# A change to a kernel

A Trainium2 kernel in raw Bass. Each change is traced through the code before it is run; then its result is given, and at the end why.

## The inputs

From the reference program:

~~~python
D_MODEL = 1024
BATCH = 1
SEQ = 256
DEPTH = 2
HEAD_DIM = 64
N_Q_HEADS = 8
N_KV_HEADS = 2
GQA_GROUP = N_Q_HEADS // N_KV_HEADS
ATTN_WIDTH = N_Q_HEADS * HEAD_DIM
KV_WIDTH = N_KV_HEADS * HEAD_DIM
QKV_COLS = ATTN_WIDTH + 2 * KV_WIDTH
CONV_WIDTH = D_MODEL - ATTN_WIDTH
IN_COLS = QKV_COLS + 3 * CONV_WIDTH
D_FF = 2752
BLOCK = 128
WINDOW = 128
N_BUCKETS = 32
MAX_DISTANCE = 128
GRID_W = 64
ROPE_THETA = 10000.0
SHORT_K = 3
HYENA_EMB = 33
HYENA_FILTER_WIDTH = 64
HYENA_MIN_DECAY = math.log(1e-2) / 0.3
HYENA_MAX_DECAY = math.log(1e-2) / 1.5
EPS = 1e-6
NEG_INF = -1e30
N_EVEN = (DEPTH + 1) // 2
N_ODD = DEPTH // 2
DEPTH_2 = 1
MEM_LEN = 256
LRU_WIDTH = 512
LRU_BLOCKS = 8
LRU_BLOCK = LRU_WIDTH // LRU_BLOCKS
CONV_WIDTH_2 = 4
LRU_C = 8.0
MLA_HEADS = 8
QK_NOPE = 64
QK_ROPE = 32
QK_HEAD = QK_NOPE + QK_ROPE
V_DIM = 64
Q_LORA = 256
KV_LORA = 128
MLA_WIDTH = MLA_HEADS * V_DIM
Q_BLOCK = 128
MIX_WIDTH = LRU_WIDTH + MLA_WIDTH
OFF_Y = LRU_WIDTH
MEM_HEADS = 4
def setup_inputs(seed=0):
    out = dict(first_inputs(seed))
    for name, value in second_inputs(seed + 1).items():
        if name != "x":
            out[name + "_2"] = value
    return out
def setup_inputs(seed=0):
    import zlib
    import numpy as np
    out = dict(_drawn_inputs(seed))
    spreads = {}
    factors = {'rel_table': 3.23,
     'norm_g': 3.282,
     'a_qk_g': 8.0,
     'a_sink': 8.0,
     'b_conv_b': 7.248,
     'c_qk_g': 8.0,
     'd_conv_b': 4.168,
     'd_f_b1': 4.389,
     'd_f_b2': 4.673,
     'd_f_b3': 3.906,
     'd_f_freq': 7.364,
     'lru_b_a_2': 64.0,
     'lru_b_i_2': 64.0,
     'q_a_norm_2': 2.679,
     'mla_q_norm_2': 3.827,
     'mla_k_norm_2': 2.885,
     'mem_attn_norm_2': 8.0,
     'mem_norm_2': 8.0,
     'mem_q_norm_2': 8.0,
     'mem_k_norm_2': 8.0,
     'ffn_conv_b_2': 64.0,
     'lru_conv_b_2': 3.65,
     'lru_out_norm_2': 4.334,
     'mla_out_norm_2': 4.944,
     'ffn_norm_2': 8.0}
    for name, (base, spread) in spreads.items():
        noise = np.random.default_rng([zlib.crc32(name.encode()), seed]).standard_normal(out[name].shape)
        drawn = base * np.exp(spread * noise) if base else spread * noise
        out[name] = __import__('jax').numpy.asarray(drawn.astype(out[name].dtype))
    for name, factor in factors.items():
        out[name] = (out[name] * factor).astype(out[name].dtype)
    return out
~~~

## The kernel

This version passes the check below. Parts that the changes do not touch are left out, as marked.

~~~python
import math
import numpy as np
import concourse.bass as bass
from concourse import mybir
ACT = mybir.ActivationFunctionType
ALU = mybir.AluOpType
AXX = mybir.AxisListType.X
F32 = mybir.dt.float32
F32R = mybir.dt.float32r
I32 = mybir.dt.int32
P = 128
S = 256
D = 1024
KD = D // P
HD = 64
NFF = 22
UNIT = 8 * P
# ... lines 18 to 21 left out
PARTS = 4
HEAD_MODS = 6
PADL, PADR = 3, 3
PW = S + PADL + PADR
NPROJ = 19
# ... lines 27 to 33 left out
    at, out = 0, {}
# ... lines 35 to 38 left out
PARAM, N_PARAM = columns([
# ... lines 40 to 46 left out
CONST, N_CONST = columns([
# ... lines 48 to 50 left out
FILTER, N_FILTER = columns([("z", S), ("w1", 64), ("w2", 64), ("w3", 64), ("w4", 1024), ("decay", 2 * 512)])
# ... lines 52 to 58 stand in the diff
    for f, (a, b, late) in enumerate([(HEAD_MODS, 20, 1), (22, 34, 1), (34, 46, 0), (46, 48, 2)]):
        n = b - a
        ffns[f] = {(k * (NFF - 1)) // n: a + k for k in range(n)}
        for c, i in ffns[f].items():
            for r in range(MOD_ROWS):
                h = 2 * c + late + r
                rows.setdefault((f, h // 2, h % 2), []).append((i, r))
# ... lines 66 to 72 stand in the diff
    items = [(("mod", i), ITEM) for i in range(HEAD_MODS)]
# ... lines 74 to 82 left out
    def proj(name, n):
        for k in range(0, n, 3):
            items.append(((name, k // 3), min(3, n - k) * UNIT))
            if name == "win0" and k + 3 in WIN_MODS:
                items.append((("mod", WIN_MODS[k + 3]), ITEM))
        units.extend(((name, j), (name, j // 3), UNIT * (j % 3)) for j in range(n))
# ... lines 89 to 102 left out
PLACE = {name: i for i, name in enumerate(WEIGHTS)}
# ... lines 104 to 111 stand in the diff
        return "pool"
    if name[0] in ("wout0", "wout1") and name[1] < 3:
# ... lines 114 to 122 left out
    def mark(self, family, *key, n=1):
        self.now[family] = self.now.get(family, 0) + n
        assert (family, key) not in self.found, (family, key)
        self.found[family, key] = self.now[family]
        return self.sem(family), n
    def at(self, family, *key):
        if self.known is not None:
            return self.sem(family), self.known[family, key]
        return self.sem(family), 1
def build(nc, stream, param_d, const_d, bias_d, filter_d, x_d, mem_d, pos_d, c_d, out_d, known):
    sig = Signals(nc, known)
    mark, at = sig.mark, sig.at
    def sb(name, cols, dt=F32):
        return nc.alloc_sbuf_tensor(name, [P, cols], dt)
    ring = sb("ring", RING * ITEM)
    WH = sb("WH", PARTS * UNIT, F32R)
    WL = sb("WL", PARTS * UNIT, F32R)
    par, con = sb("par", N_PARAM), sb("con", N_CONST)
    def chunks(name, n, dt=F32):
        return sb(name, n * S, dt)[:, :].rearrange("p (c t) -> p c t", t=S)
    X = chunks("X", KD)
    XH, XL = chunks("XH", KD, F32R), chunks("XL", KD, F32R)
    SQ = chunks("SQ", KD)
    kf_mix = sb("kf_mix", 2 * 2 * 512 + KD * S)[:, :]
    kf_flat, mix_flat = kf_mix[:, 0:2048], kf_mix[:, 2048:4096]
    KF = kf_flat.rearrange("p (a f c) -> p a f c", a=2, f=2)
    MIX = mix_flat.rearrange("p (c t) -> p c t", t=S)
    PR = sb("PR", NPROJ * PW)[:, :].rearrange("p (c t) -> p c t", t=PW)
    pr_flat = PR.rearrange("p c t -> p (c t)")
    scr = sb("scr", 2 * ITEM)
    knorm, cond = sb("knorm", 8), sb("cond", D)
    modv = sb("modv", 144)
    adav = sb("adav", 2 * 3 * 16)[:, :].rearrange("p (i k c) -> p i k c", k=2, c=8)
    SG, GH, GL = chunks("SG", 2), chunks("GH", 2, F32R), chunks("GL", 2, F32R)
    hstd, hrstd = sb("hstd", S), sb("hrstd", S)
    att = sb("att", ITEM)
    pr = att[:, 0:1024].rearrange("p (a q k) -> p a q k", a=2, q=2)
    pt = att[:, 1024:2048].rearrange("p (a k q) -> p a k q", a=2, k=2)
    V = att[:, 2048:3072].rearrange("p (t n) -> p t n", t=2)
    small = sb("small", 25)
    rates = sb("rates", 48)
    tmp = chunks("tmp", 2)
    G32 = tmp[:, 1, :]
    mrope = chunks("mrope", 2)
    rel_line_d = nc.dram_tensor("rel_line", [8, 512], F32)
    bank = [nc.alloc_psum_tensor(f"bank{b}", [P, 512], F32)[:, :] for b in range(8)]
    mod_slots = [scr[:, 0:ITEM], scr[:, ITEM:2 * ITEM], pr_flat[:, 0:ITEM], att[:, :], kf_mix[:, 0:ITEM],
                 ring[:, (RING - 1) * ITEM:RING * ITEM]]
    rel = scr[:, ITEM:2 * ITEM].rearrange("p (h m) -> p h m", m=384)
    sc = scr[:, 0:1024].rearrange("p (a q k) -> p a q k", a=2, q=2)
# ... lines 173 to 176 left out
    def prm(name, i=0, n=1, rows=P):
        a = PARAM[name][0] + i
        return par[0:rows, a:a + n]
# ... lines 180 to 182 left out
    def bst(name, rows=P):
# ... lines 184 to 190 left out
    def slot(name):
# ... lines 192 to 202 left out
        last = {}
# ... lines 204 to 221 left out
    def part(which, u, k, m=P):
        return which[:, (u % PARTS) * UNIT + k * m:(u % PARTS) * UNIT + (k + 1) * m]
# ... lines 224 to 233 left out
    body = slice(PADL, PADL + S)
# ... lines 235 to 262 left out
    HEADS = {
# ... lines 264 to 278 left out
    def gqa_head(h):
        lo = HD * (h % 2)
        return dict(q=PR[lo:lo + HD, h // 2, body], k=PR[lo:lo + HD, 4 + h // 4, body],
                    v=[V[:, t, HD * (h // 4):HD * (h // 4) + HD] for t in range(2)])
    def mla_head(h):
        return dict(q=q96[h], k=k96[h], v=[V[:, t, 64 * h:64 * h + 64] for t in range(2)])
# ... lines 285 to 309 stand in the diff
    X1 = scr4(0)
# ... lines 311 to 324 left out
    def first_unit(name):
        return UNIT_AT[name, 0]
# ... lines 327 to 330 left out
    def norm_parts(key):
        return lambda k: ("norm_high", key, k), lambda k: ("norm_low", key, k)
    def att_read(a, c):
        return ("mixed" if a == "m" else "low_att"), a, c
    ROPE_ORDER = {"c": (4, 0, 5, 1, 2, 3), "mq": range(8), "mk": range(8)}
    CONV_BANK = (3, 2, 0, 3)
    with nc.Block() as block:
        @block.sync
        def _(sp):
            sp.dma_start(par[:, :], param_d).then_inc(*mark("par_in", n=16))
            sp.dma_start(cond[:, :], c_d.partition_broadcast(P)).then_inc(*mark("c_in", n=16))
            sp.dma_start(con[:, 0:2 * P], const_d[:, 0:2 * P]).then_inc(*mark("ones_in", n=16))
            for name, n in ITEMS:
                if name[0] == "mod":
                    i = name[1]
# ... lines 346 to 351 stand in the diff
                            sp.wait_ge(*at("low_conv", l, 3))
                    sp.dma_start(mod_slots[k], stream[ITEM_AT[name], :, 0:n]).then_inc(sig.sem(f"mod_landed{k}"), 16)
                else:
                    i = PLACE[name]
                    if i == RING - 1:
                        sp.wait_ge(*at("mod_read", HEAD_MODS - 1))
# ... lines 358 to 362 left out
                if name == ("ffn", 0, 3):
                    sp.dma_start(con[:, 2 * P:N_CONST], const_d[:, 2 * P:N_CONST]).then_inc(*mark("con_in", n=16))
                if name == ("mod", 1):
                    sp.dma_start(X, x_d).then_inc(*mark("x_in", n=16))
                if name == ("ffn", 0, 2):
                    sp.wait_ge(*at("mod_read", 4))
                    sp.dma_start(kf_flat[0:32, 0:N_BIAS], bias_d).then_inc(*mark("bias_in", n=16))
                    sp.dma_start(posi, pos_d.partition_broadcast(P)).then_inc(*mark("pos_in", n=16))
# ... lines 371 to 378 stand in the diff
                if name == ("ffn", 2, 1):
                    sp.wait_ge(*at("mod_read", MODS_OF[2][0] - 1))
                    sp.dma_start(scr[:, 0:N_FILTER], filter_d).then_inc(*mark("filter_in", n=16))
                if name == ("wout2", 2):
                    sp.wait_ge(*at("lru_out", 3))
                    sp.dma_start(memt, mem_d).then_inc(*mark("mem_in", n=16))
            for m in range(KD):
                sp.wait_ge(*at("x_added", "ffn4", m))
# ... lines 387 to 389 left out
        def _(pe):
            reader = {}
            def take(b, *who):
                if b in reader:
                    pe.wait_ge(*at(*reader[b]))
                reader[b] = who
# ... lines 396 to 411 left out
            def norm_follows(k):
                def between(j):
                    if j == 2:
                        take(6, "stat_root", k)
                    norm_sum_chunk(k, j - 2)
                return between
# ... lines 418 to 499 left out
            def filter_step(c):
# ... lines 501 to 520 left out
                if 16 <= c < 20:
# ... lines 522 to 524 left out
                    for t in range(2):
# ... lines 526 to 561 stand in the diff
                r, n, o = N["rows"], len(N["src"]), N["base"]
                take(6, "head_root", k)
                pe.wait_ge(*at("head_squared", k))
                for j in range(n):
                    last = pe.matmul(bank[6][o:o + 16, 0:S], cst(N["ind"], 16 * j, 16, r), head_sq(k, j),
                                     start=(j == 0), stop=(j == n - 1))
                last.then_inc(*mark("head_sum", k))
            def head_spread(k):
                N = HEADS[k]
                r, o = N["rows"], N["base"]
                pe.wait_ge(*at("head_rstd", k))
                for j in range(len(N["src"])):
                    b = head_bank(k, j)
                    if j % 2 == 0:
                        take(N.get("bank", 4) + j // 2, "head_normed", k, j + 1)
                    a = CONST["indt"][0] + P * j
                    pe.matmul(b[0:r, (j % 2) * S:(j % 2 + 1) * S], con[o:o + 16, a:a + r], hrstd[o:o + 16, :],
                              start=True, stop=True).then_inc(*mark("head_spread", k, j))
            def rope(k):
                cos, sin, swap, r = ROPES[k]
                for i, j in enumerate(ROPE_ORDER[k]):
                    take(i % 4, "turned_sin", k, j)
# ... lines 584 to 590 stand in the diff
                    hd = A["heads"][h]
                    take(4 + h % 2, *(("scored", a, h) if A["sink"] else ("exped", a, h)))
                    for w in waits(h):
# ... lines 594 to 596 left out
                                         hd["k"], start=True, stop=True)
# ... lines 598 to 609 stand in the diff
                scores(1)
                for h in range(n):
# ... lines 612 to 614 left out
                    for t in range(2):
                        for u in range(2):
# ... lines 617 to 643 stand in the diff
                            pe.wait_ge(*at("z_ready"))
# ... lines 645 to 657 left out
                    def convolve(h):
                        if h == 0:
                            spectrum(1)
                        if 3 <= h < 7:
# ... lines 662 to 667 left out
                                                 cst("ci" if a2 == 0 else "si", f * S, S), start=(i == 0), stop=(i == 3))
# ... lines 669 to 675 stand in the diff
            w = slot(("lru", 0)).rearrange("p (d g c m) -> p d g c m", d=2, g=2, c=4)
            m = slot(("mla", 0))
# ... lines 678 to 747 left out
        def _(act):
            rstd_read, hstd_read = [], []
            sq_read, cursor = [], [0, 0]
            def split_to(last):
                while cursor[0] <= min(last, len(UNITS) - 1):
                    u = cursor[0]
                    act.wait_ge(*landed(UNITS[u][1]))
                    if u >= PARTS:
                        act.wait_ge(*at(*unit_used(u - PARTS)))
                    act.activation(part_all(WH, u), raw(u), ACT.Copy).then_inc(*mark("high", u))
                    cursor[0] += 1
            def load_table(func):
                act.activation(small[:, 24:25], prm("eps"), func).then_inc(*mark("table", cursor[1]))
                act.wait_ge(*at("table", cursor[1]))
                cursor[1] += 1
# ... lines 763 to 844 left out
            def filter_step(c):
# ... lines 846 to 861 left out
                if 17 <= c < 21:
                    a, f = (c - 17) // 2, (c - 17) % 2
                    act.wait_ge(*at("spectrum_sum", a, f))
                    act.activation(KF[:, a, f, :], bank[6 + f], ACT.Copy).then_inc(*mark("spectrum", a, f))
            def copies(name, dst, ahead=PARTS - 1, between=lambda j: None):
                n = PROJ[name]["n"]
                u0 = first_unit(name)
                split_to(u0)
                for j in range(n):
                    if j % 2 == 0:
                        act.wait_ge(*at("product", name, j))
# ... lines 873 to 878 stand in the diff
                for j in range(n - 1):
                    split_to(u0 + j + PARTS)
                    between(j)
            def splits_and_norm(name, n, k):
                load_table(ACT.Sqrt)
                begin_squares(k)
                per = KD // n
                waits = added(name)
                def between(j):
                    for c in range(per * (j - 1), per * j):
                        if c >= 0:
                            square(k, c, waits)
# ... lines 891 to 895 left out
            def head_squares(k, waits):
# ... lines 897 to 906 left out
            def head_root(k):
                o = HEADS[k]["base"]
                act.wait_ge(*at("head_sum", k))
                for w in hstd_read[-1:]:
                    act.wait_ge(*at(*w))
                hstd_read.append(("head_rstd", k))
                a = PARAM["eps"][0]
                act.activation(hstd[o:o + 16, :], bank[6][o:o + 16, 0:S], ACT.Sqrt, bias=par[o:o + 16, a:a + 1],
                               scale=1.0 / HEADS[k]["width"]).then_inc(*mark("head_root", k))
            def attention(a, between=lambda h: None):
                A = ATT[a]
                n = len(A["heads"])
                def exps(h):
# ... lines 920 to 925 left out
                    for t in range(2):
                        src = sc[:, h % 2, t, :] if A["sink"] else bank[4 + h % 2][:, t * S:(t + 1) * S]
                        last = act.activation(pr[:, h % 2, t, :], src, ACT.Exp, bias=small[:, 2 * (h % 2) + t:2 * (h % 2) + t + 1],
                                              scale=1.0 if A["sink"] else A["scale"],
                                              accum_out=small[:, 4 + 2 * (h % 2) + t:5 + 2 * (h % 2) + t])
                    last.then_inc(*mark("exped", a, h))
                def leave(h):
                    per = P // A["dv"]
                    if h % per == per - 1:
# ... lines 935 to 941 stand in the diff
                        exps(h + 1)
# ... lines 943 to 954 left out
            for l in range(2):
# ... lines 956 to 959 left out
                def between(j):
                    if j == 6:
# ... lines 962 to 974 stand in the diff
            def between(j):
                if j == 3:
                    squares_pair("cq", lambda c: [("dve_copied", "win2", 1), ("act_copied", "win2", 0)],
                                 "ckv", lambda c: [("act_copied", "win2", 2)])
                if j == 5:
                    roots("cq", "ckv")
# ... lines 981 to 1034 left out
            def between(j):
                if j == 1:
                    squares("mem", lambda c: [("mem_in",)])
                if j == 4:
                    root("mem")
# ... lines 1040 to 1042 left out
            def between(j):
                if j == 0:
                    squares("memx", added("wout2"))
                if j == 3:
                    head_squares("memk", [("dve_copied", "wmk", 3), ("act_copied", "wmk", 2)])
# ... lines 1048 to 1065 left out
        def _(pool):
# ... lines 1067 to 1071 left out
            def pool_conv(o, t, src, first, taps, w, b, done):
                tap = lambda k: src[:, first + k:first + k + S]
                ins = pool.tensor_scalar(o, tap(0), w(0), b, ALU.mult, ALU.add)
                for k in range(1, taps):
                    step(ins)
                    step(pool.tensor_scalar(t, tap(k), w(k), None, ALU.mult))
                    ins = pool.tensor_tensor(o, o, t, ALU.add)
# ... lines 1079 to 1111 left out
                        step(pool.tensor_tensor(h, h, LRU[1]["I"][:, c, :], ALU.add))
# ... lines 1113 to 1119 left out
        def _(dve):
            steps, cursor = [0], [0]
            def link(ins):
                steps[0] += 1
                ins.then_inc(*mark("dve_step", steps[0]))
                dve.wait_ge(*at("dve_step", steps[0]))
            def split_to(last):
                while cursor[0] <= min(last, len(UNITS) - 1):
                    u = cursor[0]
                    if low_engine(u) == "dve":
                        dve.wait_ge(*at("high", u))
                        dve.tensor_tensor(part_all(WL, u), raw(u), part_all(WH, u).bitcast(F32), ALU.subtract)\
                            .then_inc(*mark("low_dve", u))
                    cursor[0] += 1
# ... lines 1134 to 1159 left out
                    dve.scalar_tensor_tensor(o, N["src"][:, c, :], N["gain"][:, c:c + 1], norm_rstd(k),
                                             ALU.mult, ALU.mult).then_inc(*mark(*scaled(k, c)))
# ... lines 1162 to 1202 left out
            def conv(o, src, first, taps, w, b, last=None):
                tap = lambda k: src[:, first + k:first + k + S]
                link(dve.tensor_scalar(o, tap(0), w(0), b, ALU.mult, ALU.add))
                for k in range(1, taps):
                    ins = dve.scalar_tensor_tensor(o, tap(k), w(k), o, ALU.mult, ALU.add)
                    if k < taps - 1 or last is None:
                        link(ins)
                    else:
                        ins.then_inc(*mark(*last))
# ... lines 1212 to 1290 left out
            def filter_step(c):
# ... lines 1292 to 1299 left out
                if 8 <= c < 12:
                    a, t = (c - 8) // 2, c % 2
                    dve.wait_ge(*at("filter", a, t))
                    ins = dve.tensor_tensor(h_dec[:, a, t, :], bank[6 + t], fst("decay", 512 * t, 512), ALU.mult)
# ... lines 1304 to 1315 left out
            def copies(name, dst, ahead=PARTS - 1, between=lambda j: None):
                n = PROJ[name]["n"]
                u0 = first_unit(name)
# ... lines 1319 to 1322 left out
                        dve.tensor_copy(dst(j), src_of(name, j)).then_inc(*mark("dve_copied", name, j))
                    split_to(min(u0 + j + PARTS, u0 + n - 1 + ahead))
                    between(j)
            def resid(name, gate, between=lambda m: None):
                u0, per = first_unit(name), PROJ[name]["per"]
                split_to(u0 + PARTS - 1)
                for m in range(KD):
                    dve.wait_ge(*at("product", name, m))
                    add_x(name, m, bank[m % 4][:, 0:S], gate)
                    if m < KD - 1 and m % per == per - 1:
                        split_to(u0 + m // per + PARTS)
                    between(m)
            def split_conv(l, c):
                dve.tensor_copy(XH[:, 4 + c, :], MIX[:, 4 + c, :]).then_inc(*mark("high_conv", l, c))
                dve.wait_ge(*at("high_conv", l, c))
                dve.tensor_tensor(XL[:, 4 + c, :], MIX[:, 4 + c, :], XH[:, 4 + c, :].bitcast(F32), ALU.subtract)\
                    .then_inc(*mark("low_conv", l, c))
            def head_inverse(k):
                o = HEADS[k]["base"]
                dve.wait_ge(*at("head_root", k))
                dve.reciprocal(hrstd[o:o + 16, :], hstd[o:o + 16, :]).then_inc(*mark("head_rstd", k))
            def head_scale(k):
                N = HEADS[k]
                for j, s in enumerate(N["src"]):
                    dve.wait_ge(*at("head_spread", k, j | 1))
                    dve.scalar_tensor_tensor(s, s, N["gain"][j], head_bank(k, j)[0:N["rows"], (j % 2) * S:(j % 2 + 1) * S],
                                             ALU.mult, ALU.mult).then_inc(*mark("head_normed", k, j))
            def rope(k):
                cos, sin, _, r = ROPES[k]
                order = ROPE_ORDER[k]
# ... lines 1353 to 1365 left out
            def attention(a, between=lambda h: None):
                A = ATT[a]
                n = len(A["heads"])
                per = P // A["dv"]
                def neg(h):
                    return small[:, 2 * (h % 2):2 * (h % 2) + 2]
                def maxima(h):
# ... lines 1373 to 1376 left out
                    if A["sink"]:
                        for t in range(2):
                            ins = dve.scalar_tensor_tensor(sc[:, h % 2, t, :], bank[4 + h % 2][:, t * S:(t + 1) * S], A["scale"],
# ... lines 1380 to 1383 left out
                        ins = dve.tensor_scalar(neg(h), mx, prm("sink", h), -1.0, ALU.max, ALU.mult)
                    else:
                        link(dve.tensor_reduce(mx, bank[4 + h % 2].rearrange("p (q k) -> p q k", q=2), AXX, ALU.max))
                        ins = dve.tensor_scalar(neg(h), mx, -A["scale"], None, ALU.mult)
                    ins.then_inc(*mark("negmax", a, h))
                def low(c):
# ... lines 1390 to 1396 stand in the diff
                    if h + 1 < n:
# ... lines 1398 to 1420 left out
            for l in range(2):
                if l == 0:
                    norm_parts_of(("sub", 0, 0))
                else:
                    norm(("sub", 1, 0))
                ffn(2 * l)
# ... lines 1427 to 1458 stand in the diff
                        c = (j - 7) % 4
                        o = (MIX[:, 4 + c, :], X1[:, c, :], VH[:, c, :])[(j - 7) // 4]
                        conv(o, PR[:, j, :], PADL - 1, 3, lambda k: prm("dconv_w", 12 * k + j - 7), prm("dconv_b", j - 7))
                    def between(j):
                        if j == 10:
                            head_inverse("c")
                        if j == 12:
                            head_scale("c")
                        if j >= 12:
                            short_conv(j - 1)
                        if j >= 16:
                            z_mul(j - 16)
# ... lines 1471 to 1476 left out
                    def convolved(h):
                        if h < 2:
                            dve.wait_ge(*at("z_spectrum", h))
                            zc, zs = bank[2 * h], bank[2 * h + 1]
                            kc, ks = KF[:, 0, h, :], KF[:, 1, h, :]
# ... lines 1482 to 1505 left out
            def between(j):
                if j == 7:
                    for k in ("cq", "ckv"):
                        norm(k)
                if 5 <= j < 9:
                    c = j - 5
                    dve.wait_ge(*at(*copied("win2", 4 + c)))
                    conv(LRU[0]["X"][:, c, :], PR[:, c, :], 0, 4, lambda k: prm("lconv_w", 4 * k + c),
                         prm("lconv_b", c), last=("lru_in", c))
# ... lines 1515 to 1521 left out
                link(dve.tensor_tensor(L["I"], L["I"], L["X"], ALU.mult))
# ... lines 1523 to 1590 left out
    con = np.zeros((P, N_CONST), np.float32)
# ... lines 1592 to 1621 left out
    rows = (np.arange(P) % 64) // 2
# ... lines 1623 to 1645 left out
def lay_out(i):
# ... lines 1647 to 1651 left out
    for n, src in (("a", "a_qk_g"), ("c", "c_qk_g")):
        for k, what in enumerate(("qg", "kg")):
            put_p(f"{n}_{what}", np.tile(f[src][0, k], 2)[:, None])
    put_p("sink", np.tile(f["a_sink"][0], (P, 1)))
    for name, src in (("bconv_w", "b_conv_w"), ("bconv_b", "b_conv_b"), ("dconv_w", "d_conv_w"), ("dconv_b", "d_conv_b"),
                      ("skip", "d_skip"), ("attn_norm", "attn_norm_2"), ("lconv_w", "lru_conv_w_2"),
                      ("lconv_b", "lru_conv_b_2"), ("l_ba", "lru_b_a_2"), ("l_bi", "lru_b_i_2"), ("l_lam", "lru_lambda_2"),
                      ("qa_norm", "q_a_norm_2"), ("kva_norm", "kv_a_norm_2"), ("lru_norm", "lru_out_norm_2"),
                      ("mla_norm", "mla_out_norm_2"), ("mem_attn_norm", "mem_attn_norm_2"), ("mem_norm", "mem_norm_2"),
                      ("memq_norm", "mem_q_norm_2"), ("memk_norm", "mem_k_norm_2"), ("ffn_norm", "ffn_norm_2"),
# ... lines 1662 to 1672 left out
    con, bi, fi = constants()
# ... lines 1674 to 1681 left out
    def ffn(n, w1, w3, w2):
# ... lines 1683 to 1685 left out
        for j in range(NFF + 1):
            rows = [a[:, j].reshape(P, -1), b[:, j].reshape(P, -1)] if j < NFF else []
            blocks["ffn", n, j] = np.concatenate(rows + ([c[j - 1]] if j else []), 1)
    def proj(name, w, per=3):
        a = chunked(w)
        for k in range(0, a.shape[1], per):
            blocks[name, k // per] = a[:, k:k + per]
    for l in range(2):
        for k in range(2):
# ... lines 1695 to 1701 stand in the diff
    gates = np.zeros((P, 2, 2, 4, P), np.float32)
    for d in range(2):
        for g, src in enumerate(("lru_w_a_2", "lru_w_i_2")):
# ... lines 1705 to 1725 left out
def kernel(**inputs):
    import concourse.bacc as bacc
    from concourse.bass_utils import run_bass_kernel_spmd
    arrays = lay_out(inputs)
    known = None
    for _ in range(2):
        nc = bacc.Bacc("TRN2", target_bir_lowering=False, num_devices=1, dynamic_dma_scratch_size=4096)
        args = [nc.dram_tensor(f"in_{n}", a.shape, mybir.dt.from_np(a.dtype), kind="ExternalInput").ap()
                for n, a in arrays.items()]
        out = nc.dram_tensor("out", (P, KD, S), F32, kind="ExternalOutput").ap()
        known = build(nc, *args, out, known)
# ... lines 1737 to 1739 left out
~~~

## The check

Each version is built for the chip and then run in the instruction-level simulator with its race detector on. The run must end, and the outputs must be finite and agree with the reference within bounds. A version can fail by a data race, a semaphore race, a deadlock, NaN or inf, wrong values, a read of memory that it has not written, or a refusal by the build. The simulator fills memory that was never written with NaN and refuses most reads of bytes that still belong to an earlier tile. The race detector takes semaphore waits and drains, with what follows from them, as order. Queue order serves between TensorE's matmuls and transposes, except in the row-tile case below; on another engine it does not order a compute instruction's write after an earlier compute instruction's read, whatever the distance. It also counts as data races, when nothing orders them, two engines on one PSUM bank and 32-partition quadrant, reads included; two matmuls from different row tiles of one tiling mode into one bank and quadrant; and two Pool instructions in which different Q7 cores both read or both write the same 16 partitions, the cores being counted from each operand's start partition. A wait on an engine's compute instruction covers its earlier compute instructions. Most reads of SBUF or PSUM bytes last written under another tensor's name are refused, padding included.

## Change 1, to the kernel above

~~~diff
--- before.py
+++ after.py
@@ -52,7 +52,7 @@
 def mod_plan():
     slot = {i: i for i in range(HEAD_MODS)}
     slot.update({i: i % 4 for i in range(HEAD_MODS, 20)})
-    slot.update({20: 0, 21: 1})
+    slot.update({20: 0, 21: 4})
     slot.update({i: i % 4 for i in range(22, 34)})
     slot.update({i: 2 + i % 2 for i in range(34, 48)})
     ffns, rows = {}, {}
@@ -66,7 +66,7 @@
     win = {3: 20, 6: 21}
     for j, i in win.items():
         for r in range(MOD_ROWS):
-            rows.setdefault(("win0", j + r), []).append((i, r))
+            rows.setdefault(("win0", j - 2 + r), []).append((i, r))
     return slot, ffns, rows, win
 MOD_SLOT, MODS_OF, MOD_ROW_AT, WIN_MODS = mod_plan()
 def stream_plan():
@@ -104,8 +104,13 @@
 COLS = dict(ITEMS)
 ITEM_AT = {name: i for i, (name, _) in enumerate(ITEMS)}
 UNIT_AT = {name: i for i, (name, _, _) in enumerate(UNITS)}
+WIN0_ORDER = list(range(7)) + [k + c for c in range(4) for k in (11, 15, 7)]
+def conv_role(j):
+    return (j - 7) // 3, ("input", "factor", "gate")[(j - 7) % 3]
 def low_engine(u):
     name = UNITS[u][0]
+    if name[0] == "win0" and name[1] >= 7:
+        return "pool"
     if name[0] in ("w1", "w3", "w2"):
         return "pool" if name[0] == "w2" else "dve"
     if name[0] in ("win0", "win1") and name[1] >= 12:
@@ -285,25 +290,37 @@
     def mem_head(h):
         return dict(q=PR[:, h, body], k=MK[:, h, :], v=[V[:, t, P * h:P * h + P] for t in range(2)])
     ATT = {
-        "a": dict(heads=[gqa_head(h) for h in range(8)], dv=64, scale=HD ** -0.5, sink=True),
+        "a": dict(heads=[gqa_head(h) for h in range(8)], dv=64, scale=HD ** -0.5, sink=True, bank=3),
         "c": dict(heads=[gqa_head(h) for h in range(8)], dv=64, scale=HD ** -0.5, sink=False),
         "m": dict(heads=[mla_head(h) for h in range(8)], dv=64, scale=96 ** -0.5, sink=False),
         "e": dict(heads=[mem_head(h) for h in range(4)], dv=P, scale=P ** -0.5, sink=False),
     }
+    def att_out(a, c):
+        if "bank" in ATT[a]:
+            return bank[ATT[a]["bank"]][:, (c % 2) * S:(c % 2 + 1) * S]
+        return bank[c % 4][:, 0:S]
     PROJ = {name: dict(n=n, kc=KD, per=1) for name, n in
             (("win0", 19), ("win1", 19), ("win2", 12), ("wout0", 8), ("wout1", 8), ("wout2", 8), ("wmk", 4), ("wmq", 4))}
     PROJ["wmo"] = dict(n=8, kc=4, per=2)
+    PROJ["win0"]["banks"] = 3
+    def proj_bank(name, j):
+        return j % PROJ[name].get("banks", 4)
     RESID = ("wout0", "wout1", "wout2", "wmo")
     def copied(name, j):
         if name in RESID:
             return "x_added", name, j
+        if name == "win0" and j >= 7:
+            c, role = conv_role(j)
+            return ("act_copied", name, j) if role == "input" else (f"conv_{role}", c)
         return ("act_copied" if j % 2 == 0 else "dve_copied"), name, j
     def src_of(name, j):
-        s = bank[j % 4][:, 0:S]
+        s = bank[proj_bank(name, j)][:, 0:S]
         return s.rearrange("p (t n) -> p t n", t=2) if name in ("win0", "win1") and j == 6 else s
     def proj_dst(name, j):
         if name == "win2":
             return PR[:, (j + 8) % 12, body]
+        if name == "win0" and j >= 7:
+            return PR[:, WIN0_ORDER[j], body]
         return V[:, :, 0:P] if name in ("win0", "win1") and j == 6 else PR[:, j, body]
     def scr4(i, n=4):
         return scr[:, i * S:(i + n) * S].rearrange("p (c t) -> p c t", t=S)
@@ -346,6 +363,9 @@
                     k = MOD_SLOT[i]
                     for p in [p for p in range(i) if MOD_SLOT[p] == k][-1:]:
                         sp.wait_ge(*at("mod_read", p))
+                    if i == WIN_MODS[6]:
+                        sp.wait_ge(*at("line_out"))
+                        sp.wait_ge(*at("pos_angle"))
                     for l in range(2):
                         if i == MODS_OF[2 * l + 1][0]:
                             sp.wait_ge(*at("low_att", "ac"[l], 3))
@@ -371,8 +391,8 @@
                 if name == ("ffn", 0, 14):
                     sp.wait_ge(*at("line_ready"))
                     sp.dma_start(rel_line_d.ap(), line).then_inc(*mark("line_out", n=16))
-                if name == ("win0", 6):
-                    sp.wait_ge(*at("mod_read", WIN_MODS[6]))
+                if name == ("win0", 2):
+                    sp.wait_ge(*at("mod_read", 17))
                     sp.wait_ge(*at("line_out"))
                     skew = bass.AP(rel_line_d, 1, [[1, P], [512, 8], [1, 384]])
                     sp.dma_start(rel, skew).then_inc(*mark("rel_in", n=16))
@@ -526,36 +546,46 @@
                         last = pe.matmul(bank[6 + f], cst("cf" if a == 0 else "sf", t * S + f * P, P),
                                          eo[:, a, t, :], start=(t == 0), stop=(t == 1))
                     last.then_inc(*mark("spectrum_sum", a, f))
-            def proj(name, high, low, between=lambda j: None):
+            def projection(name, high, low, order=None):
                 q = PROJ[name]
                 kc, per = q["kc"], q["per"]
-                def passes(j, parts):
+                def passes(j, parts, ks=None, last_ks=True):
                     u = UNIT_AT[name, j // per]
-                    blk, b = (j % per) * kc, j % 4
+                    blk, b = (j % per) * kc, proj_bank(name, j)
                     tokens = name in ("win0", "win1") and j == 6
                     for p in parts:
                         w, x = {"hh": (WH, XH), "hl": (WH, XL), "lh": (WL, XH)}[p]
-                        if p == "hh":
+                        opens = p == "hh" and (ks is None or ks[0] == order[0])
+                        if opens:
                             take(b, *copied(name, j))
                             pe.wait_ge(*at("high", u))
                         if p == "lh":
                             pe.wait_ge(*at(*low_of(u)))
                         for t in (range(2) if tokens else (0,)):
-                            for k in range(kc):
+                            for k in (ks or range(kc)):
                                 if j == 0 and p != "lh":
                                     pe.wait_ge(*at(*(high(k) if p == "hh" else low(k))))
-                                first, wk = p == "hh" and k == 0 and t == 0, part(w, u, blk + k)
+                                first, wk = opens and k == (ks or [0])[0] and t == 0, part(w, u, blk + k)
                                 lhs, rhs, o = (x[:, k, t * P:(t + 1) * P], wk, bank[b][:, t * P:(t + 1) * P]) if tokens \
                                     else (wk, x[:, k, :], bank[b][:, 0:S])
                                 last = pe.matmul(o, lhs, rhs, start=first, stop=(p == parts[-1] and k == kc - 1),
                                                  skip_group_check=True)
                     return last
-                for j in range(2):
-                    passes(j, ["hh", "lh"])
+                order = order or list(range(kc))
+                return passes
+            def proj_first(name, passes, groups=(None,)):
+                for ks in groups:
+                    for j in range(2):
+                        passes(j, ["hh", "lh"], ks)
                 for j in range(2):
                     passes(j, ["hl"]).then_inc(*mark("product", name, j))
-                for j in range(2, q["n"]):
-                    passes(j, ["hh", "hl", "lh"]).then_inc(*mark("product", name, j))
+            def unit(name, passes, j):
+                passes(j, ["hh", "hl", "lh"]).then_inc(*mark("product", name, j))
+            def proj(name, high, low, between=lambda j: None, groups=(None,)):
+                passes = projection(name, high, low, [k for g in groups for k in g or ()])
+                proj_first(name, passes, groups)
+                for j in range(2, PROJ[name]["n"]):
+                    unit(name, passes, j)
                     between(j)
             def head_sum(k):
                 N = HEADS[k]
@@ -584,7 +614,7 @@
                     pe.wait_ge(*at("head_normed", k, j))
                     pe.matmul(bank[i % 4][0:r, 0:S], swap, HEADS[k]["src"][j], start=True, stop=True)\
                         .then_inc(*mark("swapped", k, j))
-            def attention(a, waits, between=lambda h: None):
+            def attention(a, waits, between=lambda h: None, fill=lambda h, k: None):
                 A = ATT[a]
                 n = len(A["heads"])
                 def scores(h):
@@ -598,12 +628,17 @@
                     last.then_inc(*mark("scores", a, h))
                 def attend(h):
                     per = P // A["dv"]
-                    b, lo = (h // per) % 4, A["dv"] * (h % per)
-                    if h % per == 0:
-                        take(b, *att_read(a, h // per))
+                    c, lo = h // per, A["dv"] * (h % per)
+                    if h % per == 0 and "bank" in A:
+                        if c == 0:
+                            take(A["bank"], *att_read(a, n // per - 1))
+                        if c >= 2:
+                            pe.wait_ge(*at(*att_read(a, c - 2)))
+                    elif h % per == 0:
+                        take(c % 4, *att_read(a, c))
                     pe.wait_ge(*at("turned", a, h))
                     for u in range(2):
-                        last = pe.matmul(bank[b][lo:lo + A["dv"], 0:S], A["heads"][h]["v"][u], pt[:, h % 2, u, :],
+                        last = pe.matmul(att_out(a, c)[lo:lo + A["dv"], :], A["heads"][h]["v"][u], pt[:, h % 2, u, :],
                                          start=(u == 0), stop=(u == 1))
                     last.then_inc(*mark("attended", a, h))
                 scores(0)
@@ -617,27 +652,44 @@
                             last = pe.transpose(bank[6 + h % 2][:, u * S + t * P:u * S + (t + 1) * P],
                                                 pr[:, h % 2, t, u * P:(u + 1) * P], ident)
                     last.then_inc(*mark("probs_turned", a, h))
+                    fill(h, 0)
                     if h + 2 < n:
                         scores(h + 2)
+                    fill(h, 1)
                     if h > 0:
                         attend(h - 1)
+                    fill(h, 2)
                 attend(n - 1)
+            def win0_and_attention():
+                passes = projection("win0", *norm_parts(("sub", 0, 1)))
+                proj_first("win0", passes)
+                for j in range(2, 8):
+                    unit("win0", passes, j)
+                pe.wait_ge(*at("con_in"))
+                head_sum("a")
+                unit("win0", passes, 8)
+                head_spread("a")
+                unit("win0", passes, 9)
+                def fill(h, k):
+                    last = passes(10 + h, [("hh", "hl", "lh")[k]])
+                    if k == 2:
+                        last.then_inc(*mark("product", "win0", 10 + h))
+                attention("a", lambda h: [("head_normed", "a", 5)], fill=fill)
+                unit("win0", passes, 18)
             pe.wait_ge(*at("ones_in"))
             norm(("sub", 0, 0))
             for l in range(2):
                 ffn(2 * l)
                 a = "ac"[l]
                 def between(j):
-                    if l == 0 and j == 8:
-                        pe.wait_ge(*at("con_in"))
                     if j == 8:
                         head_sum(a)
                     if j == 11:
                         head_spread(a)
-                proj(f"win{l}", *norm_parts(("sub", l, 1)), between=between)
                 if l == 0:
-                    attention("a", lambda h: [("head_normed", "a", 5)])
+                    win0_and_attention()
                 else:
+                    proj(f"win{l}", *norm_parts(("sub", l, 1)), between=between)
                     for t in range(2):
                         take(4 + t, "z_copied", t)
                         if t == 0:
@@ -669,7 +721,8 @@
                             last.then_inc(*mark("conv_sum", c))
                     attention("c", lambda h: [("rotated", "c", h // 2), ("rotated", "c", 4 + h // 4)], convolve)
                 proj(f"wout{l}", lambda k: ("mixed", a, k) if k < 4 else ("high_conv", l, k - 4),
-                     lambda k: ("low_att", a, k) if k < 4 else ("low_conv", l, k - 4), between=norm_follows(("sub", l, 2)))
+                     lambda k: ("low_att", a, k) if k < 4 else ("low_conv", l, k - 4), between=norm_follows(("sub", l, 2)),
+                     groups=((4, 5, 6, 0, 1, 2), (7, 3)))
                 norm_end(("sub", l, 2), 6)
                 ffn(2 * l + 1)
             proj("win2", *norm_parts("attn2"), between=lambda j: norm_pair("cq", "ckv") if j == 4 else None)
@@ -873,6 +926,28 @@
                         act.activation(dst(j), src_of(name, j), ACT.Copy).then_inc(*mark("act_copied", name, j))
                     split_to(min(u0 + j + PARTS, u0 + n - 1 + ahead))
                     between(j)
+            def win0_copies():
+                u0 = first_unit("win0")
+                split_to(u0)
+                for j in range(7):
+                    if j % 2 == 0:
+                        win0_copy(j)
+                    split_to(u0 + j + PARTS)
+                    if j == 5:
+                        head_squares("a", [("dve_copied", "win0", 5), ("act_copied", "win0", 4)])
+                win0_copy(7)
+                split_to(u0 + 7 + PARTS)
+                head_root("a")
+                load_table(ACT.Exp)
+                split_to(u0 + 8 + PARTS)
+            def win0_copy(j):
+                act.wait_ge(*at("product", "win0", j))
+                act.activation(proj_dst("win0", j), src_of("win0", j), ACT.Copy).then_inc(*mark("act_copied", "win0", j))
+            def win0_with_head(h):
+                j = 9 + h
+                if conv_role(j)[1] == "input":
+                    win0_copy(j)
+                split_to(first_unit("win0") + j + PARTS)
             def splits(name, n, between):
                 u0 = first_unit(name)
                 split_to(u0 + PARTS - 1)
@@ -935,7 +1010,7 @@
                         c = h // per
                         act.wait_ge(*at("attended", a, h))
                         o = PR[:, c, body] if a == "m" else XH[:, c, :]
-                        act.activation(o, bank[c % 4][:, 0:S], ACT.Copy).then_inc(*mark("mixed", a, c))
+                        act.activation(o, att_out(a, c), ACT.Copy).then_inc(*mark("mixed", a, c))
                 exps(0)
                 for h in range(n):
                     if h + 1 < n:
@@ -962,13 +1037,16 @@
                         head_squares(a, [("dve_copied", name, 5), ("act_copied", name, 4)])
                     if j == 9:
                         head_root(a)
-                copies(name, lambda j: proj_dst(name, j), between=between)
-                load_table(ACT.Exp)
-                if l == 1:
+                if l == 0:
+                    win0_copies()
+                    attention("a", win0_with_head)
+                else:
+                    copies(name, lambda j: proj_dst(name, j), between=between)
+                    load_table(ACT.Exp)
                     for t in range(2):
                         act.wait_ge(*at("z_turned", t))
                         act.activation(ZT[:, t, :], bank[4 + t], ACT.Copy).then_inc(*mark("z_copied", t))
-                attention(a)
+                    attention("c")
                 splits_and_norm(f"wout{l}", 8, ("sub", l, 2))
                 ffn(2 * l + 1)
             norm("attn2", added("ffn3"))
@@ -1390,7 +1468,7 @@
                     if a == "m":
                         return
                     dve.wait_ge(*at("mixed", a, c))
-                    dve.tensor_tensor(XL[:, c, :], bank[c % 4][:, 0:S], XH[:, c, :].bitcast(F32), ALU.subtract)\
+                    dve.tensor_tensor(XL[:, c, :], att_out(a, c), XH[:, c, :].bitcast(F32), ALU.subtract)\
                         .then_inc(*mark("low_att", a, c))
                 maxima(0)
                 for h in range(n):
@@ -1427,32 +1505,35 @@
                 norm(("sub", l, 1))
                 name = f"win{l}"
                 if l == 0:
-                    dve.wait_ge(*at("line_out"))
-                    def gated_conv(j):
-                        c = j - 15
-                        dve.wait_ge(*at("act_copied", name, j - j % 2))
-                        dve.wait_ge(*at("dve_copied", name, j - 1 + j % 2))
-                        link(dve.tensor_tensor(PR[:, 11 + c, body], PR[:, 11 + c, body], PR[:, j, body], ALU.mult))
-                        o = MIX[:, 4 + c, :]
-                        conv(o, PR[:, 11 + c, :], PADL - 1, 3, lambda k: prm("bconv_w", 4 * k + c), prm("bconv_b", c))
-                        link(dve.tensor_tensor(o, o, PR[:, 7 + c, body], ALU.mult))
-                    def between(j):
+                    u0 = first_unit(name)
+                    split_to(u0)
+                    for j in range(7):
+                        if j % 2 == 1:
+                            dve.wait_ge(*at("product", name, j))
+                            dve.tensor_copy(proj_dst(name, j), src_of(name, j)).then_inc(*mark("dve_copied", name, j))
+                        split_to(u0 + j + PARTS)
                         mod_rows("win0", j)
-                        if j == 10:
-                            head_inverse("a")
-                        if j == 12:
-                            head_scale("a")
-                        if j >= 17:
-                            gated_conv(j - 2)
-                    copies(name, lambda j: proj_dst(name, j), between=between)
-                    dve.wait_ge(*at("product", name, 18))
+                    head_inverse("a")
+                    head_scale("a")
+                    def conv_unit(j):
+                        c, role = conv_role(j)
+                        src, g, o = src_of(name, j), PR[:, 11 + c, :], MIX[:, 4 + c, :]
+                        if role == "factor":
+                            dve.wait_ge(*at("act_copied", name, j - 1))
+                            dve.wait_ge(*at("product", name, j))
+                            dve.tensor_tensor(g[:, body], g[:, body], src, ALU.mult).then_inc(*mark("conv_factor", c))
+                            dve.wait_ge(*at("conv_factor", c))
+                            conv(o, g, PADL - 1, 3, lambda k: prm("bconv_w", 4 * k + c), prm("bconv_b", c))
+                        if role == "gate":
+                            dve.wait_ge(*at("product", name, j))
+                            dve.tensor_tensor(o, o, src, ALU.mult).then_inc(*mark("conv_gate", c))
+                            dve.wait_ge(*at("conv_gate", c))
+                            split_conv(0, c)
+                    conv_unit(8)
                     dve.wait_ge(*at("rel_in"))
-                    def rest(h):
-                        if h < 2:
-                            gated_conv(17 + h)
-                        elif h < 6:
-                            split_conv(0, h - 2)
-                    attention("a", rest)
+                    attention("a", lambda h: conv_unit(9 + h))
+                    conv_unit(17)
+                    conv_unit(18)
                 else:
                     def short_conv(j):
                         dve.wait_ge(*at(*copied(name, j)))
@@ -1695,7 +1776,10 @@
             ffn(2 * l + k, f["ffn_w1"][l, k], f["ffn_w3"][l, k], f["ffn_w2"][l, k])
         w = f["w_in"][l]
         k0, k1 = w[:, 512:576], w[:, 576:640]
-        proj(f"win{l}", np.concatenate([w[:, :512], k0, k0, k1, k1, w[:, 640:]], 1))
+        w = np.concatenate([w[:, :512], k0, k0, k1, k1, w[:, 640:]], 1)
+        if l == 0:
+            w = w.reshape(D, 19, P)[:, WIN0_ORDER].reshape(D, 19 * P)
+        proj(f"win{l}", w)
         proj(f"wout{l}", f["w_out"][l])
     w = padded(f["w_in_2"][0], D, 12 * P)
     proj("win2", np.concatenate([w[:, 8 * P:], w[:, :8 * P]], 1))
~~~

### Trace

1. Hunks in order.
 - mod_plan: mod 21 moves from slot 1 to slot 4 (`kf_mix[:, 0:ITEM]`); win0 mod rows shift by -2.
 - `WIN0_ORDER`, `conv_role`, `low_engine`: win0 units 7 and up are reordered; their low split goes to Pool.
 - ATT/PROJ helpers: attention "a" output goes to bank 3 halves; win0 uses banks `j % 3`; `copied` and `proj_dst` are changed.
 - SP: mod 21 waits `line_out` and `pos_angle`; the `rel` load moves to item ("win0", 2).
 - PE: `proj` is split into `projection`, `proj_first` and `unit`, with k groups.
 - PE attention: `fill`, bank 3 handling, `win0_and_attention`; wout gets groups.
 - ACT: `win0_copies`, `win0_copy`, `win0_with_head`, `att_out`.
 - DVE: `att_out` in `low`; `conv_unit` replaces `gated_conv`; the `line_out` wait is removed.
 - Host: w_in columns are permuted for l = 0.

2. Column order. `WIN0_ORDER` is 0..6, then 11,15,7, 12,16,8, 13,17,9, 14,18,10: 19 entries. Unit 7 is input c=0 to PR 11, unit 8 factor c=0, unit 9 gate c=0; unit 16 is input c=3, 17 factor, 18 gate. The host applies the same list, and the products are (11+c)*(15+c), then times (7+c), as before. This agrees.

3. Does mod 21 in slot 4 destroy anything? It covers kf_mix 0:3072. MIX chunks 4..7 start at 2048+1024 = 3072, outside it. SP waits `mod_read` 4, `line_out` and `pos_angle` first. Whether another bias reader follows `pos_angle` is in left-out lines. Slot 1's last user is now mod 17, matched by `sp.wait_ge(*at("mod_read", 17))` before `rel`. With three rows per item (144 columns of modv for 48 mods), the keys are 1..3 and 4..6, all inside DVE's loop over j = 0..6.

4. DVE no longer waits `line_out` directly. `mod_rows("win0", 4)` needs mod 21 landed, and SP issued that only after waiting `line_out`. The first MIX write, in `conv_unit(8)`, comes later. The definition of `line` is left out, so its relation to DVE's PR write at j=1 cannot be settled here.

5. k groups for wout: order is [4,5,6,0,1,2,7,3]. For j=0, group one opens with start at k=4; group two has `ks[0]` = 7, not 4, so no start. Units from 2 on have ks None and start at k=0. Each unit opens its bank once, and for units 0 and 1 the final hl pass covers all eight k. In group two, k=3 follows the stop flag at k=7; the Trainium skill's page on PSUM gives `last_mm` no observable effect, so the sums stand.

6. PE fill waits, for deadlock. At h=0 unit 10 takes bank 1, last read as unit 7 by ACT, which copied it before attention. At h=1 unit 11 takes bank 2, waiting `conv_factor` 0 from `conv_unit(8)`. At h=3 unit 13 takes bank 1, waiting `act_copied` 10, issued in `win0_with_head(1)` after product 10 of PE's h=0. At h=7 unit 17 takes bank 2, waiting `conv_factor` 2 for unit 14, whose product PE made at h=4. Each wait points backwards; no cycle is visible.

7. Bank 3. Chunk 1 (head 2) writes columns 256:512 with no wait of its own, while ACT and DVE may read columns 0:256 of the same bank and quadrants. Is that a bank race? The Trainium skill's "PSUM bank collisions raise a hardware error" section says disjoint columns still collide. Order could come from head 3's transposes waiting on DVE work issued after `low(0)`. Those DVE loop lines are left out, so this stays undecided.

8. What do the filling matmuls read? `{"hh": (WH, XH), "hl": (WH, XL), "lh": (WL, XH)}`, with `x[:, k, :]` for k = 0..7. Units 10..17 run inside attention and unit 18 after it, so all eight chunks of XH and XL must keep the normed input until unit 18 ends. Previously the whole `proj` finished before attention.

9. Who writes XH during attention? DVE runs `attention("a", lambda h: conv_unit(9 + h))`. At h=0, j=9 is gate c=0: it waits `product` 9, multiplies MIX 4, waits `conv_gate` 0, then calls `split_conv(0, c)`:
 `dve.tensor_copy(XH[:, 4 + c, :], MIX[:, 4 + c, :])`, followed by the XL[:, 4, :] write.
 Product 9 covers PE only through unit 9. Unit 10 (fill at h=0) reads XH[:, 4, :] and XL[:, 4, :] with no relation to this write. Unit 12's `take(0, ...)` waits `conv_gate` 0, which is incremented before `split_conv`, so it orders neither side.

10. Could PE have finished reading by then? At DVE h=0 PE still owes units 11..18. Unit 18 reads XH[:, 4, :] after attention, and no DVE wait before `split_conv(0, 0)` can require unit 18: that unit follows heads whose maxima DVE has yet to compute. The overwrite therefore precedes some of the reads on every schedule.

11. ACT does the same: `leave(1)` waits `attended` head 1 and runs `act.activation(o, att_out(a, c), ACT.Copy)` with `o = XH[:, c, :]`, c=0. PE issues attend(1) at its h=2, before unit 12's lh part in `fill(2, 2)`, which reads XH[:, 0, :]. `low` then overwrites XL[:, 0, :]. No wait covers units 12 to 18.

12. Is there a second copy of the normed input? `XH, XL = chunks("XH", KD, F32R), chunks("XL", KD, F32R)` is one allocation each, and neither `projection` nor `att_out` redirects them. Nothing closes the question: it is a write-after-read hazard across engines, and the remaining win0 columns (inputs, factors and gates for c = 1..3) would also be computed from attention and convolution outputs.

13. Other places. PR chunk 14, used by `conv_unit(17)` after the last `low_att`, starts at column 14*262 = 3668, beyond mod slot 2's 3072. The next use of bank 3, wout0 j=3, waits `low_att` 3 through `take`. Unit 18 on bank 0 is followed by wout0 j=0 waiting `conv_gate` 3. These hold.

14. Weighing. The XH/XL overwrite is certain by construction, since PE reads from units 10 on are unordered with DVE's `split_conv(0, 0)` and ACT's `mixed` 0 write. With the race detector on, it should be reported as a data race before the wrong outputs are compared. The bank 3 question would fall under the same class. The forecast is a data race on XH/XL chunk 4 or chunk 0.

Verdict before the run: it fails with a data race (chance of passing: 3 in 100).

### Result

The version failed with a data race.

~~~text
RaceCondition: Single-core race (core 0)
WRITE(XH) without proper synchronization with prior op READ(XH) which is PE instruction #1890, but this WRITE is only synchronized with PE instructions through #1881.
Prior Instruction I-2771 :  PE Matmult out=[dt.float32@bank1_set:[[512, 128], [1, 256]]] in=[dt.float32r@XH_set+1024:[[2048, 128], [1, 256]], dt.float32r@WH_set+512:[[4096, 128], [1, 128]]] start_tensor_calc=False stop_tensor_calc=False tile_size=(128, 128) tile_position=(0, 0) 
Current Instruction I-16691 : DVE TensorCopy wait:S[conv_gate]>=1 out=[dt.float32r@XH_set+1024:[[2048, 128], [1, 256]]] in=[dt.float32@kf_mix_set+3072:[[4096, 128], [1, 256]]]  update:S[high_conv]++1
~~~

## Trying a fix

Step 9 found this fault. PE instruction #1890 is the matmul read of `XH+1024`, chunk 4, into bank1, unit 10. The DVE TensorCopy I-16691, behind `conv_gate`>=1, is `split_conv(0, 0)`, ordered only through #1881. The output parts need storage of their own.

~~~diff
--- before.py
+++ after.py
@@ -153,4 +153,8 @@
     KF = kf_flat.rearrange("p (a f c) -> p a f c", a=2, f=2)
     MIX = mix_flat.rearrange("p (c t) -> p c t", t=S)
+    OH = kf_flat.bitcast(F32R).rearrange("p (c t) -> p c t", t=S)
+    OL = mix_flat.bitcast(F32R).rearrange("p (c t) -> p c t", t=S)
+    def operands(first):
+        return (OH, OL) if first else (XH, XL)
     PR = sb("PR", NPROJ * PW)[:, :].rearrange("p (c t) -> p c t", t=PW)
     pr_flat = PR.rearrange("p c t -> p (c t)")
@@ -550,4 +554,5 @@
                 q = PROJ[name]
                 kc, per = q["kc"], q["per"]
+                xh, xl = operands(name == "wout0")
                 def passes(j, parts, ks=None, last_ks=True):
                     u = UNIT_AT[name, j // per]
@@ -555,5 +560,5 @@
                     tokens = name in ("win0", "win1") and j == 6
                     for p in parts:
-                        w, x = {"hh": (WH, XH), "hl": (WH, XL), "lh": (WL, XH)}[p]
+                        w, x = {"hh": (WH, xh), "hl": (WH, xl), "lh": (WL, xh)}[p]
                         opens = p == "hh" and (ks is None or ks[0] == order[0])
                         if opens:
@@ -633,6 +638,6 @@
                         if c == 0:
                             take(A["bank"], *att_read(a, n // per - 1))
-                        if c >= 2:
-                            pe.wait_ge(*at(*att_read(a, c - 2)))
+                        if c >= 1:
+                            pe.wait_ge(*at(*att_read(a, c - 1)))
                     elif h % per == 0:
                         take(c % 4, *att_read(a, c))
@@ -1010,5 +1015,5 @@
                         c = h // per
                         act.wait_ge(*at("attended", a, h))
-                        o = PR[:, c, body] if a == "m" else XH[:, c, :]
+                        o = PR[:, c, body] if a == "m" else operands(a == "a")[0][:, c, :]
                         act.activation(o, att_out(a, c), ACT.Copy).then_inc(*mark("mixed", a, c))
                 exps(0)
@@ -1412,7 +1417,8 @@
                     between(m)
             def split_conv(l, c):
-                dve.tensor_copy(XH[:, 4 + c, :], MIX[:, 4 + c, :]).then_inc(*mark("high_conv", l, c))
+                xh, xl = operands(l == 0)
+                dve.tensor_copy(xh[:, 4 + c, :], MIX[:, 4 + c, :]).then_inc(*mark("high_conv", l, c))
                 dve.wait_ge(*at("high_conv", l, c))
-                dve.tensor_tensor(XL[:, 4 + c, :], MIX[:, 4 + c, :], XH[:, 4 + c, :].bitcast(F32), ALU.subtract)\
+                dve.tensor_tensor(xl[:, 4 + c, :], MIX[:, 4 + c, :], xh[:, 4 + c, :].bitcast(F32), ALU.subtract)\
                     .then_inc(*mark("low_conv", l, c))
             def head_inverse(k):
@@ -1469,5 +1475,6 @@
                         return
                     dve.wait_ge(*at("mixed", a, c))
-                    dve.tensor_tensor(XL[:, c, :], att_out(a, c), XH[:, c, :].bitcast(F32), ALU.subtract)\
+                    xh, xl = operands(a == "a")
+                    dve.tensor_tensor(xl[:, c, :], att_out(a, c), xh[:, c, :].bitcast(F32), ALU.subtract)\
                         .then_inc(*mark("low_att", a, c))
                 maxima(0)
~~~

`XH` and `XL` keep the normed input through unit 18. The eight high and eight low chunks fill exactly the 4096 columns of `kf_mix`, free after mod 21 is read; convolution lows replace `MIX` in place. Bank 3 now waits for the previous chunk's readers. Risks are the float32r views, left-out users of `kf_mix`, and a cycle if DVE likely issues `low` later than assumed. They leave moderate confidence. Chance of passing: 66 in 100.

The patched version was refused by the build.

~~~text
DOES NOT COMPILE: [INTERNAL_ERROR] [NCC_INLA001] Unhandled exception with message: === BIR verification failed ===
Reason: Instruction output is consumed by FP32r matmult I-3104 but is not rounded to FP32r
Instruction: I-60
Opcode: DMACopy
Instruction Source: (DMACopy: I-60)Source Kernel "kernel:"File "kernel.py",line 377
Output index: 0
Argument AP:
Access Pattern: [[4096,128],[1,3072]]
Offset: 0
Memory Location: {kf_mix}@SB<0,126816>(128x16384)#Internal DebugInfo: <kf_mix||[128, 4096]>
[cut]
~~~

### A second try, on top of the first

The first try's cause stands untested and its patch fell short: the build refused it before any run. FP32r matmult I-3104 reads a view of `kf_mix`, while DMACopy I-60 writes `kf_mix` from offset 0 over 3072 columns, a plain mod item, unrounded. Viewing that tensor through `bitcast(F32R)` was the mistake: matmul operands must stay in `XH` and `XL`, whose writers round. A repair must therefore delay their overwrite. Attention outputs now wait as float32 in `MIX` chunks 0 to 3, columns 2048 to 3071, free once mod 21 is read; convolution outputs already lie in chunks 4 to 7. DVE splits all eight after `conv_unit(18)`, which waits for product 18, the last reader of the normed input. wout0 waits for the new `high_att` marks, and bank 3 for `mixed`.

~~~diff
--- before.py
+++ after.py
@@ -153,8 +153,4 @@
     KF = kf_flat.rearrange("p (a f c) -> p a f c", a=2, f=2)
     MIX = mix_flat.rearrange("p (c t) -> p c t", t=S)
-    OH = kf_flat.bitcast(F32R).rearrange("p (c t) -> p c t", t=S)
-    OL = mix_flat.bitcast(F32R).rearrange("p (c t) -> p c t", t=S)
-    def operands(first):
-        return (OH, OL) if first else (XH, XL)
     PR = sb("PR", NPROJ * PW)[:, :].rearrange("p (c t) -> p c t", t=PW)
     pr_flat = PR.rearrange("p c t -> p (c t)")
@@ -353,5 +349,5 @@
         return lambda k: ("norm_high", key, k), lambda k: ("norm_low", key, k)
     def att_read(a, c):
-        return ("mixed" if a == "m" else "low_att"), a, c
+        return ("mixed" if a in ("a", "m") else "low_att"), a, c
     ROPE_ORDER = {"c": (4, 0, 5, 1, 2, 3), "mq": range(8), "mk": range(8)}
     CONV_BANK = (3, 2, 0, 3)
@@ -554,5 +550,4 @@
                 q = PROJ[name]
                 kc, per = q["kc"], q["per"]
-                xh, xl = operands(name == "wout0")
                 def passes(j, parts, ks=None, last_ks=True):
                     u = UNIT_AT[name, j // per]
@@ -560,5 +555,5 @@
                     tokens = name in ("win0", "win1") and j == 6
                     for p in parts:
-                        w, x = {"hh": (WH, xh), "hl": (WH, xl), "lh": (WL, xh)}[p]
+                        w, x = {"hh": (WH, XH), "hl": (WH, XL), "lh": (WL, XH)}[p]
                         opens = p == "hh" and (ks is None or ks[0] == order[0])
                         if opens:
@@ -726,5 +721,5 @@
                             last.then_inc(*mark("conv_sum", c))
                     attention("c", lambda h: [("rotated", "c", h // 2), ("rotated", "c", 4 + h // 4)], convolve)
-                proj(f"wout{l}", lambda k: ("mixed", a, k) if k < 4 else ("high_conv", l, k - 4),
+                proj(f"wout{l}", lambda k: ("high_att" if l == 0 else "mixed", a, k) if k < 4 else ("high_conv", l, k - 4),
                      lambda k: ("low_att", a, k) if k < 4 else ("low_conv", l, k - 4), between=norm_follows(("sub", l, 2)),
                      groups=((4, 5, 6, 0, 1, 2), (7, 3)))
@@ -1015,5 +1010,5 @@
                         c = h // per
                         act.wait_ge(*at("attended", a, h))
-                        o = PR[:, c, body] if a == "m" else operands(a == "a")[0][:, c, :]
+                        o = PR[:, c, body] if a == "m" else (MIX if a == "a" else XH)[:, c, :]
                         act.activation(o, att_out(a, c), ACT.Copy).then_inc(*mark("mixed", a, c))
                 exps(0)
@@ -1417,8 +1412,7 @@
                     between(m)
             def split_conv(l, c):
-                xh, xl = operands(l == 0)
-                dve.tensor_copy(xh[:, 4 + c, :], MIX[:, 4 + c, :]).then_inc(*mark("high_conv", l, c))
+                dve.tensor_copy(XH[:, 4 + c, :], MIX[:, 4 + c, :]).then_inc(*mark("high_conv", l, c))
                 dve.wait_ge(*at("high_conv", l, c))
-                dve.tensor_tensor(xl[:, 4 + c, :], MIX[:, 4 + c, :], xh[:, 4 + c, :].bitcast(F32), ALU.subtract)\
+                dve.tensor_tensor(XL[:, 4 + c, :], MIX[:, 4 + c, :], XH[:, 4 + c, :].bitcast(F32), ALU.subtract)\
                     .then_inc(*mark("low_conv", l, c))
             def head_inverse(k):
@@ -1472,9 +1466,8 @@
                     ins.then_inc(*mark("negmax", a, h))
                 def low(c):
-                    if a == "m":
+                    if a in ("a", "m"):
                         return
                     dve.wait_ge(*at("mixed", a, c))
-                    xh, xl = operands(a == "a")
-                    dve.tensor_tensor(xl[:, c, :], att_out(a, c), xh[:, c, :].bitcast(F32), ALU.subtract)\
+                    dve.tensor_tensor(XL[:, c, :], att_out(a, c), XH[:, c, :].bitcast(F32), ALU.subtract)\
                         .then_inc(*mark("low_att", a, c))
                 maxima(0)
@@ -1536,5 +1529,4 @@
                             dve.tensor_tensor(o, o, src, ALU.mult).then_inc(*mark("conv_gate", c))
                             dve.wait_ge(*at("conv_gate", c))
-                            split_conv(0, c)
                     conv_unit(8)
                     dve.wait_ge(*at("rel_in"))
@@ -1542,4 +1534,12 @@
                     conv_unit(17)
                     conv_unit(18)
+                    for c in range(4):
+                        split_conv(0, c)
+                    for c in range(4):
+                        dve.wait_ge(*at("mixed", "a", c))
+                        dve.tensor_copy(XH[:, c, :], MIX[:, c, :]).then_inc(*mark("high_att", "a", c))
+                        dve.wait_ge(*at("high_att", "a", c))
+                        dve.tensor_tensor(XL[:, c, :], MIX[:, c, :], XH[:, c, :].bitcast(F32), ALU.subtract)\
+                            .then_inc(*mark("low_att", "a", c))
                 else:
                     def short_conv(j):
~~~

The first write to `XH` or `XL` now follows product 18, so all eight chunks stay intact, and only rounding writers feed the matmuls. No column is added. Bank 3 waits on ACT's `mixed` alone, whose inputs come from earlier heads. One semaphore family is new. Left-out users of `MIX` chunks 0 to 3, and a second fault hidden by the first, remain the risks; the odds favour a pass. Chance of passing: 72 in 100.

The patched version passed the check.

The run confirms that the patched version builds and passes; it was not run on a chip. The patch cures the fault, since every split into `XH` and `XL` follows product 18. It gives up overlapping those splits with attention "a", and most of the reason for the `groups` of wout0. The tighter bank 3 wait was not tested alone. The second try's words "matmul operands must stay in `XH` and `XL`" and "A repair must therefore delay their overwrite" go further than the message: another buffer whose writers all round would also meet the build's rule. "free once mod 21 is read" rests partly on left-out lines.

## Why change 1 failed

The rule is the checker's: a write on one engine must be ordered after an earlier read on another. Before the change, `dve.wait_ge(*at("product", name, 18))` stood before attention and gave DVE's writes that order. The second fault has the build's rule: DMACopy I-60 writes `kf_mix`, the tensor that FP32r matmult I-3104 reads, and does not round to FP32r. A chip is harmed by the first: by the code, unit 18 reads overwritten data.

The trace in hindsight. The forecast was right. Step 9 decided it, with step 10 showing that unit 18 must read overwritten data.

Step 14 is false where it says "PE reads from units 10 on are unordered with" the `mixed` 0 write. ACT waits `attended` 1, which PE issues after units 10 and 11 and after the hh and hl passes of unit 12, so for that write only the lh pass of unit 12 and later reads are not ordered before it. For `split_conv(0, 0)` the words hold for unit 10, which the message names, but not for every later unit. From unit 14 at the latest, PE has waited for `conv_factor` 1, which DVE marks after that split, so those reads are ordered after the write and get overwritten data.

Step 11 is false for the same reason where it says "No wait covers units 12 to 18": `attended` 1 covers the hh and hl passes of unit 12. The result does not show that second pair; the patched version sends that write to `MIX`.

Step 7's doubt on bank 3 is not settled by any message. The patched version makes each chunk of attention "a" wait for the ACT read of the one before, and DVE no longer reads that bank there.

To carry over. When part of a projection is moved into a later phase, list every write that phase makes to the projection's operand buffers and find, for each, a wait or a chain of waits that covers the last moved read of the values it overwrites. A wait on the projection's last product that is removed or moved is the first to account for. A buffer that takes over as an FP32r operand meets the build's rule if its writers all round.
